# A change to a kernel

A Trainium2 kernel in raw Bass. Each change is traced through the code before it is run; then its result is given, and at the end why.

## The inputs

From the reference program:

~~~python
D_MODEL = 1024
BATCH = 1
SEQ = 256
DEPTH = 2
GRID_W = 64
CTX_LEN = 256
N_MIXERS = 2
N_HEADS = 16
HEAD_DIM = D_MODEL // N_HEADS
D_FF = 2816
CONV_WIDTH = 31
WIN_R = 8
WIN_C = 16
N_MOD = 9
N_CONV_LAYERS = (DEPTH + 1) // 2
N_NA_LAYERS = DEPTH // 2
RMS_EPS = 1e-6
LN_EPS = 1e-5
MASK_VALUE = -1e30
PLE_DIM = 256
R_HEADS = 4
R_DK = 64
R_DV = 128
R_CHUNK = 128
ROPE_BASE = 10000.0
M_HEADS = 4
M_DK = 64
M_DV = 128
M_CHUNK = 64
M_CONV = 4
AB_MIX = R_HEADS * R_DV + M_HEADS * M_DV
AB_SIZES = (R_HEADS * R_DK, R_HEADS * R_DK, R_HEADS * R_DV, R_HEADS * R_DV,
            M_HEADS * M_DK, M_HEADS * M_DK, M_HEADS * M_DV, M_HEADS * M_DV,
            M_HEADS, M_HEADS)
AB_COLS = sum(AB_SIZES)
N_KV_GROUPS = 2
HEAD_DIM_2 = 64
CMP_BLOCK = 32
CMP_STRIDE = 16
CMP_HIDDEN = 256
SLC_BLOCK = 64
N_SELECT = 16
WINDOW = 512
Q_BLOCK = 128
NSA_SIZES = (N_HEADS * HEAD_DIM_2,) + (N_KV_GROUPS * HEAD_DIM_2,) * 6 + (N_HEADS * 3,)
NSA_COLS = sum(NSA_SIZES)
FFN_CONV = 3
def setup_inputs(seed=0):
    out = dict(first_inputs(seed))
    for name, value in second_inputs(seed + 1).items():
        if name != "x":
            out[name + "_2"] = value
    return out
def setup_inputs(seed=0):
    import zlib
    import numpy as np
    out = dict(_drawn_inputs(seed))
    spreads = {}
    factors = {'conv_b_pw1': 8.0,
     'conv_b_dw': 4.378,
     'conv_ln_g': 3.309,
     'conv_ln_b': 8.0,
     'conv_b_pw2': 4.296,
     'na_b_qkv': 4.886,
     'na_rpb': 8.0,
     'na_b_o': 4.555,
     'ab_norm_g_2': 2.731,
     'ab_conv_b_2': 6.08,
     'ab_ret_norm_g_2': 7.4,
     'ab_ig_b_2': 200.0,
     'ab_m_norm_g_2': 8.0,
     'nsa_norm_g_2': 8.0,
     'nsa_q_norm_g_2': 8.0,
     'nsa_k_norm_g_2': 8.0,
     'nsa_cmp_pos_k_2': 8.0,
     'nsa_gate_b_2': 6.809,
     'ffn_norm_g_2': 3.084,
     'ffn_conv_b_2': 4.537,
     'ple_norm_g_2': 5.47,
     'ple_gate_norm_g_2': 8.0,
     'nsa_cmp_pos_v_2': 8.0}
    for name, (base, spread) in spreads.items():
        noise = np.random.default_rng([zlib.crc32(name.encode()), seed]).standard_normal(out[name].shape)
        drawn = base * np.exp(spread * noise) if base else spread * noise
        out[name] = jnp.asarray(drawn.astype(out[name].dtype))
    for name, factor in factors.items():
        out[name] = (out[name] * factor).astype(out[name].dtype)
    return out
~~~

## The kernel

This version passes the check below. Parts that the changes do not touch are left out, as marked.

~~~python
from contextlib import ExitStack
import numpy as np
import concourse.bass as bass
from concourse import mybir
F32 = mybir.dt.float32
F32R = mybir.dt.float32r
ALU = mybir.AluOpType
ACT = mybir.ActivationFunctionType
AX = mybir.AxisListType
P = 128
D = 1024
KC = D // P
T = 256
C = 256
F = 2816
FC = F // P
RAW = 6
SPLIT = 4
TILE = KC * P
GROUP = 8
GJ = GROUP + 4
BODY = 2 * GJ
LAST = 6
# ... lines 24 to 31 left out
CB = 31
MASKED = -1e30
NC_CMP = 15
PLE = 256
assert FC == 2 * GROUP + LAST and BODY % RAW == 0 and BODY % SPLIT == 0
FFN_JOBS = 2 * GJ + LAST + 4
class Stage:
    def __init__(self, w, j, m, part, a, q):
        self.w, self.j, self.m, self.part, self.a, self.q = w, j, m, part, a, q
def plan():
    stages, at = {}, [0] * 6
# ... lines 43 to 50 stand in the diff
        ("ffn4", ffn, 0, 0, FC, FC),
        ("ple_e0", (2, 4), 0, 2, 0, 0), ("ple_g0", (8, 4), 0, 0, 4, 0),
        ("nsa_in", (16, 8), 0, 0, 0, 0), ("nsa_mlp", (8, 2), 0, 0, 0, 0), ("nsa_out", (8, 4), 0, 0, 0, 0),
        ("ffn5", ffn, 0, 0, FC, FC),
        ("ple_e1", (2, 4), 0, 2, 0, 0), ("ple_g1", (8, 4), 0, 0, 4, 0),
    ):
        stages[name] = Stage(*at)
        at = [x + y for x, y in zip(at, (tiles, jobs, mods, parts, acts, hidden))]
    assert at[2] == 144
    return stages, at[0], at[1]
STAGES, NTILES, NJOBS = plan()
STOPS = {'ffn0': 'pw1', 'conv': 'ffn1', 'ffn2': 'na_qk', 'na': 'ffn3', 'first': 'ab_in', 'ab': 'ffn4', 'ffn4': 'ple_e0', 'ple0': 'nsa_in', 'nsa': 'ffn5'}
COLS = {}
_at = 0
for _name, _n in (
# ... lines 66 to 70 left out
    ("w2v", 2 * DH), ("ffn_norm_g", 2 * KC), ("ffn_conv_w", 2 * 3 * FC), ("ffn_conv_b", 2 * FC),
# ... lines 72 to 78 left out
for _name, _n in (
    ("ident", P), ("mean_all", P), ("ones", P), ("mean64", P), ("mean128", P), ("rot", P),
    ("cos", T), ("sin", T), ("causal", P), ("causal_t", P), ("decay", 4 * T), ("window", GRID),
# ... lines 82 to 86 left out
def build(nc, x_in, params, consts, cond, weights, mod_w, rpb, p_in, out, stop=None):
    ctx = ExitStack()
    with ctx:
# ... lines 90 to 96 left out
        X = sb("X", [P, KC, T + C])
# ... lines 98 to 101 left out
        with nc.sbuf_tensor("HDH", [P, GROUP, T + C], F32R) as HDH:
            with nc.sbuf_tensor("HDL", [P, GROUP, T + C], F32R) as HDL:
# ... lines 104 to 107 left out
        mod_ring = sb("mod_ring", [P, 2, TILE])
        CB = sb("CB", [P, 2, TILE])
# ... lines 110 to 130 left out
        def const(name, a=0, n=None):
            at, size = CONST[name]
            return con[:, at + a:at + a + (size - a if n is None else n)]
# ... lines 134 to 140 left out
        def both(k, at):
            ap = U[:, k, at:at + T]
            return bass.AP(ap.tensor, ap.offset, [ap.ap[0], [SEG, 2], [1, T]])
# ... lines 144 to 155 left out
        consts_in = sem("consts_in")
        x_loaded = sem("x_loaded")
        cond_in = sem("cond_in")
# ... lines 159 to 164 left out
        mod_done = sem("mod_done")
# ... lines 166 to 203 left out
        norm_no = {n: i for i, n in enumerate(
            ("ffn0", "conv", "ln", "ffn1", "ffn2", "na", "ffn3", "final",
             "ab", "ffn4", "e0", "pg0", "nsa", "ffn5", "e1", "pg1"))}
        summed = ("conv", "ffn1", "ffn2", "na", "ffn3", "final", "ffn4", "ffn5")
# ... lines 208 to 216 left out
        PIN = X[:, 0:4, T:2 * T]
# ... lines 218 to 240 left out
        ffn_conv_w = col("ffn_conv_w", 0, 6 * FC).rearrange("p (j f o) -> p j f o", j=6, o=1)
        ffn_conv_b = col("ffn_conv_b", 0, 2 * FC).rearrange("p (j f o) -> p j f o", j=2, o=1)
# ... lines 243 to 290 left out
        ngate_ready = sem("ngate_ready")
        pc_exp = sem("pc_exp")
        ns_ready = sem("ns_ready")
        ns_max = sem("ns_max")
        np_ready = sem("np_ready")
        ndg_ready = sem("ndg_ready")
        npt_ready = sem("npt_ready")
        npts_ready = sem("npts_ready")
        no_ready = sem("no_ready")
        no_out = sem("no_out")
# ... lines 301 to 310 stand in the diff
                    sp.wait_ge(w_lo, n - RAW + 1 + RAW * i)
# ... lines 312 to 318 stand in the diff
                for n in range(RAW):
                    load(RAW + n, i)
            for n in range(RAW * (laps + 1), total):
                load(n)
            if stop == "first":
                sp.wait_ge(x_normed, KC)
            else:
                sp.wait_ge(drained, NJOBS if stop is None else STAGES[STOPS[stop]].j)
            sp.dma_start(out, X[:, :, 0:T]).then_inc(out_sent, 16)
            sp.wait_ge(out_sent, 16)
# ... lines 329 to 331 left out
        def _(pe):
# ... lines 333 to 339 left out
            def job(j, w, n, src=None, ks=KC, norm=None, hidden=None, i=0):
# ... lines 341 to 344 left out
                for k in range(ks):
                    if norm is not None:
                        pe.wait_ge(h_hi, KC * split_no[norm] + k + 1)
                    if hidden is not None:
                        pe.wait_ge(hid_ready, hidden + k + 1 + GROUP * i)
# ... lines 350 to 353 left out
                for k in range(ks):
                    if norm is not None:
# ... lines 356 to 361 left out
            def token_job(j, w, n):
                W = [[part.rearrange("p (k m) n -> p k (m n)", k=4) for part in t] for t in tiles(w)]
                banks_free(j)
                for s in range(n):
                    ps = pair_banks(j)[s // 2][:, (s % 2) * 2 * P:(s % 2 + 1) * 2 * P]
                    t = slice(s * P, (s + 1) * P)
                    for k in range(KC):
                        for a, b in ((HNH, 0), (HNH, 1), (HNL, 0)):
                            mm = nc.tensor.matmul(ps, a[:, k, t], W[k // 4][b][:, k % 4, :],
                                                  start=(k == 0 and (a, b) == (HNH, 0)),
                                                  stop=(k == KC - 1 and a is HNL))
                mm.then_inc(tile_used, 2)
            def ffn(name, n):
                S = STAGES[name]
                with pe.Fori(0, 2) as i:
                    for k in range(GROUP):
                        job(S.j + k, S.w + 2 * k, n, norm=name, i=i)
                    for k in range(4):
                        job(S.j + GROUP + k, S.w + 2 * (GROUP + k), n, (HDH, HDL), hidden=S.q, i=i)
                j, w = S.j + 2 * GJ, S.w + 2 * BODY
                for k in range(LAST):
                    job(j + k, w + 2 * k, n)
                for k in range(4):
                    job(j + LAST + k, w + 2 * (LAST + k), n, (HDH, HDL), ks=LAST, hidden=S.q + 2 * GROUP)
            def stats(name, n):
                first = 0
                if name in summed:
                    first = KC - 2
# ... lines 390 to 392 left out
                for c in range(first, KC):
# ... lines 394 to 417 left out
            pe.wait_ge(consts_in, 16)
            stats("ffn0", T + C)
            ffn("ffn0", T + C)
            if stop == "ffn0": return
            stats("conv", T + C)
            S = STAGES["pw1"]
            for k in range(9):
                if k < 8:
                    job(S.j + k, S.w + 2 * k, T + C, norm="conv")
# ... lines 427 to 443 left out
            S = STAGES["pw2"]
            for k in range(4):
                job(S.j + k, S.w + 2 * k, T + C, norm="ln")
            if stop == "conv": return
            stats("ffn1", T + C)
            ffn("ffn1", T + C)
            stats("ffn2", T + C)
            ffn("ffn2", T + C)
            if stop == "ffn2": return
            stats("na", T + C)
            S = STAGES["na_qk"]
            for k in range(8):
                job(S.j + k, S.w + 2 * k, T if k < 4 else T + C, norm="na")
# ... lines 457 to 497 left out
            if stop == "na": return
            stats("ffn3", T)
            ffn("ffn3", T)
            stats("final", T)
            if stop == "first": return
# ... lines 503 to 584 left out
            ffn("ffn4", T)
# ... lines 586 to 699 left out
            ffn("ffn5", T)
            per_layer(1)
        @block.scalar
        def _(act):
# ... lines 704 to 717 left out
            def load_mod(m, i=0):
                if m >= 2:
                    act.wait_ge(mod_acc, m - 1 + 2 * GROUP * i)
                act.dma_start(mod_ring[:, m % 2, :], mod_w[m + 2 * GROUP * i, :, :])\
                    .then_inc(mod_landed[m % 2], 16)
            def squares(name, n, c, ready, src=X):
# ... lines 724 to 734 left out
            def last_jobs(name, n, w, ready, first=0):
                for k in range(first, 4):
# ... lines 737 to 742 left out
            def norm(name, n, ready, shift=None, src=X, eps="eps6"):
# ... lines 744 to 750 left out
                if name in scaled_no:
                    for c in range(KC):
                        act.wait_ge(scaled, KC * scaled_no[name] + c + 1)
                        if shift is None:
                            ins = nc.scalar.activation(HNH[:, c, 0:n], H32[:, c, 0:n], ACT.Copy)
                        else:
                            for s in range(n // T):
                                t = slice(s * T, (s + 1) * T)
                                ins = nc.scalar.activation(HNH[:, c, t], H32[:, c, t], ACT.Identity,
                                                           bias=shift[:, c, s:s + 1])
                        ins.then_inc(h_hi, 1)
            def x_from(name, per=1):
# ... lines 763 to 773 stand in the diff
                        if q + k >= 2:
                            act.wait_ge(hid_ready, q + k - 1 + GROUP * i)
                        g = (j + k) % 3
                        src = pair_banks(j + k)[0][:, 0:n]
                        if causal is None:
                            nc.scalar.activation(G[:, g, 0:n], src, ACT.Silu).then_inc(act_out, 1)
                        else:
                            f = f0 + k + GROUP * i
                            c = FC * causal + f0 + k + 1
                            nc.scalar.activation(G[:, g, 0:T], src, ACT.Identity,
                                                 scale=ffn_conv_w[:, 3 * causal + 2, f],
                                                 bias=ffn_conv_b[:, causal, f]).then_inc(act_out, 1)
                            act.wait_ge(conv_out, c + GROUP * i)
                            nc.scalar.activation(G[:, g, T:2 * T], G[:, g, 0:T], ACT.Gelu_apprx_tanh)\
                                .then_inc(gelu_out, 1)
                        feed(w + 2 * (k + 1), i)
                    if last and then is not None:
                        last_jobs(then, n, w + 2 * chunks, after(name), 1)
                    else:
                        for k in range(1, 4 if last else 5):
# ... lines 794 to 802 stand in the diff
            def per_layer(i):
                act.wait_ge(p_loaded, 16)
                pin = PIN[:, 2 * i:2 * i + 2, :]
                nc.scalar.activation(PSPLIT[0], pin, ACT.Copy).then_inc(p_hi, 1)
                feed(STAGES[f"ple_e{i}"].w)
                norm(f"e{i}", T, x_from(f"ple_e{i}", 2), src=E)
                act.wait_ge(x_normed, KC * plain_no[f"e{i}"] + 1)
                norm(f"pg{i}", T, after(f"ffn{4 + i}"))
                S = STAGES[f"ple_g{i}"]
                for k in range(4):
                    feed(S.w + 2 * k)
                    act.wait_ge(tile_used, S.w + 2 * k + 2)
                    act.wait_ge(drained, S.j + k - 1)
                    a, b = pair_banks(S.j + k)
                    g = (S.j + k) % 3
                    nc.scalar.activation(G[:, g, 0:T], a[:, 0:T], ACT.Sigmoid)
                    nc.scalar.activation(G[:, g, T:2 * T], b[:, 0:T], ACT.Sigmoid).then_inc(act_out, 1)
# ... lines 820 to 841 stand in the diff
                nc.scalar.activation(G[:, g, :], pair_banks(S.j + k)[1][:, :], ACT.Sigmoid,
                                     bias=col("b_pw1", KC + k)).then_inc(act_out, 1)
            norm("ln", T + C, lambda c: act.wait_ge(cv_centred, c + 1), src=CV, eps="eps5")
            for c in range(KC):
                act.wait_ge(cvn_ready, c + 1)
                link(nc.scalar.activation(CV[:, c, :], CV[:, c, :], ACT.Silu, scale=col("ln_g", c),
                                          bias=col("ln_b", c)))
                nc.scalar.activation(HNH[:, c, :], CV[:, c, :], ACT.Copy).then_inc(h_hi, 1)
# ... lines 850 to 858 stand in the diff
            feeds("na_v", 4)
            def exponentials(u):
                act.wait_ge(s_max, u + 1)
                if u >= 2:
                    act.wait_ge(pt_ready, u - 1)
                nc.scalar.activation(NP[:, u % 2, :], bank[u % 4][:, :], ACT.Exp, bias=NM[:, u:u + 1],
                                     accum_out=SUM[:, u:u + 1]).then_inc(p_ready, 1)
            def copy_transposed(u):
                h, t = u // 2, u % 2
# ... lines 868 to 881 left out
            last_jobs("ffn3", T, STAGES["na_o"].w, x_from("na_o", 2))
            if stop == "na": return
            norm("ffn3", T, x_from("na_o", 2), mod(1, 6))
            ffn("ffn3", T, then="final")
            norm("final", T, after("ffn3"))
            if stop == "first": return
# ... lines 888 to 929 left out
            ffn("ffn4", T, causal=0)
# ... lines 931 to 1000 left out
            ffn("ffn5", T, causal=1)
            per_layer(1)
        @block.vector
        def _(dve):
# ... lines 1005 to 1014 left out
            def lo(t, i=0):
                if t >= NTILES:
                    return
                dve.wait_ge(w_hi, t + 1 + BODY * i)
                nc.vector.tensor_tensor(wl[t % SPLIT][:, :], raw[t % RAW][:, :],
                                        wh[t % SPLIT][:, :].bitcast(F32), ALU.subtract).then_inc(w_lo, 1)
            def feed(w, i=0):
                lo(w + 2, i)
                lo(w + 3, i)
# ... lines 1024 to 1026 left out
            def norm(name, n, gains, src=X, dst=None, shift=None):
# ... lines 1028 to 1036 left out
                if not dst:
                    for c in range(KC):
                        dve.wait_ge(h_hi, KC * split_no[name] + c + 1)
                        if shift is None:
# ... lines 1041 to 1053 left out
            def mod_unit(m, i=0):
                per = 2 * GROUP * i
                dve.wait_ge(mod_landed[m % 2], 16 * (m // 2 + 1) + 16 * GROUP * i)
                if m >= 1:
                    dve.wait_ge(mod_done, m + per)
                nc.vector.tensor_tensor_reduce(junk[:, :], mod_ring[:, m % 2, :], CB[:, 0, :], 1.0, 0.0,
                                               ALU.mult, ALU.add, MA[:, m % 2, 0:1])
                nc.vector.tensor_tensor_reduce(mod_ring[:, m % 2, :], mod_ring[:, m % 2, :], CB[:, 1, :],
                                               1.0, 0.0, ALU.mult, ALU.add, MA[:, m % 2, 1:2])\
                    .then_inc(mod_acc, 1)
# ... lines 1064 to 1072 stand in the diff
                        A_, B_ = pair_banks(j + k)
                        dve.wait_ge(act_out, a + k + 1 + GROUP * i)
                        gg = G[:, g, 0:n]
                        if causal is not None:
                            c = FC * causal + f0 + k + 1
                            f = f0 + k + GROUP * i
                            nc.vector.scalar_tensor_tensor(
                                out=G[:, g, 1:T], in0=A_[:, 0:T - 1], scalar=ffn_conv_w[:, 3 * causal + 1, f],
                                in1=G[:, g, 1:T], op0=ALU.mult, op1=ALU.add).then_inc(tap_out, 1)
                            dve.wait_ge(tap_out, c + GROUP * i)
                            nc.vector.scalar_tensor_tensor(
                                out=G[:, g, 2:T], in0=A_[:, 0:T - 2], scalar=ffn_conv_w[:, 3 * causal, f],
                                in1=G[:, g, 2:T], op0=ALU.mult, op1=ALU.add).then_inc(conv_out, 1)
# ... lines 1086 to 1092 stand in the diff
                        (layer, nn), before = gate
                        if m is not None:
                            dve.wait_ge(mod_done, m + 2 * chunks + 2 * GROUP * i)
                        nc.vector.tensor_scalar(GT[:, :, :], mod(layer, nn), 0.5, None, ALU.mult)\
                            .then_inc(gt_ready, 1)
                        dve.wait_ge(gt_ready, before + 1 + i)
                    for k in range(4):
                        feed(w + 2 * (chunks + k), i)
                        dve.wait_ge(tile_used, w + 2 * (chunks + k) + 2 + BODY * i)
                        for f, ps in enumerate(pair_banks(j + chunks + k)):
                            c = 2 * k + f
                            for s in range(n // T):
                                t = slice(s * T, (s + 1) * T)
                                if gate is None:
                                    ins = nc.vector.tensor_tensor(X[:, c, t], X[:, c, t], ps[:, t], ALU.add)
                                else:
                                    ins = nc.vector.scalar_tensor_tensor(
                                        out=X[:, c, t], in0=ps[:, t], scalar=GT[:, c, s:s + 1],
# ... lines 1111 to 1119 stand in the diff
                    feed(S.w + 2 * k)
                    dve.wait_ge(tile_used, S.w + 2 * k + 2)
                    for f, ps in enumerate(pair_banks(S.j + k)):
                        c = 2 * k + f
                        for s in range(n // T):
                            t = slice(s * T, (s + 1) * T)
                            ins = nc.vector.tensor_scalar(ps[:, t], ps[:, t], col(bias, c),
                                                          mod(layer, 5)[:, c, s:s + 1], ALU.add, ALU.mult)
                        link(ins)
                        ins = nc.vector.tensor_tensor(X[:, c, 0:n], X[:, c, 0:n], ps[:, 0:n], ALU.add)
# ... lines 1130 to 1132 left out
            def drain_plain(name):
                S = STAGES[name]
                for k in range(4):
                    feed(S.w + 2 * k)
                    dve.wait_ge(tile_used, S.w + 2 * k + 2)
                    for f, ps in enumerate(pair_banks(S.j + k)):
                        c = 2 * k + f
                        ins = nc.vector.tensor_tensor(X[:, c, 0:T], X[:, c, 0:T], ps[:, 0:T], ALU.add)
                    ins.then_inc(drained, 1)
            def per_layer(i):
# ... lines 1143 to 1160 left out
                for k in range(4):
                    feed(S.w + 2 * k)
                    dve.wait_ge(act_out, S.a + k + 1)
                    g = G[:, (S.j + k) % 3, :].rearrange("p (f t) -> p f t", f=2)
                    link(nc.vector.tensor_tensor(g, g, E[:, 2 * k:2 * k + 2, :], ALU.mult))
                    nc.vector.tensor_tensor(X[:, 2 * k:2 * k + 2, 0:T], X[:, 2 * k:2 * k + 2, 0:T], g, ALU.add)\
                        .then_inc(drained, 1)
            dve.wait_ge(params_in, 16)
            def add_taps(k):
                dve.wait_ge(taps_done, TAPS_PE * (k + 1))
# ... lines 1171 to 1184 stand in the diff
            dve.wait_ge(h_lo, KC * (split_no["conv"] + 1))
            for s in range(3):
                nc.vector.memset(U[:, :, s * SEG:s * SEG + PAD], 0.0)
            S = STAGES["pw1"]
            for k in range(8):
                feed(S.w + 2 * k)
                dve.wait_ge(act_out, S.a + k + 1)
                nc.vector.scalar_tensor_tensor(
# ... lines 1193 to 1199 stand in the diff
                                             ALU.mult, ALU.add))
                for tap in range(1, TAPS - TAPS_PE):
                    link(nc.vector.scalar_tensor_tensor(
                        out=cv, in0=both(k, tap), scalar=col("w_dw", tap * KC + k), in1=cv,
                        op0=ALU.mult, op1=ALU.add))
                if k >= 1:
                    add_taps(k - 1)
            add_taps(KC - 1)
            dve.wait_ge(mu_ready, 1)
            for c in range(KC):
                nc.vector.tensor_tensor(CV[:, c, :], CV[:, c, :], bank[1][:, :], ALU.subtract)\
                    .then_inc(cv_centred, 1)
            dve.wait_ge(std_ready, norm_no["ln"] + 1)
            link(nc.vector.reciprocal(bank[1][:, :], STD[:, :]))
            for c in range(KC):
                nc.vector.tensor_tensor(CV[:, c, :], CV[:, c, :], bank[1][:, :], ALU.mult)\
                    .then_inc(cvn_ready, 1)
            for c in range(KC):
                dve.wait_ge(h_hi, KC * split_no["ln"] + c + 1)
                nc.vector.tensor_tensor(HNL[:, c, :], CV[:, c, :], HNH[:, c, :].bitcast(F32), ALU.subtract)\
# ... lines 1220 to 1234 stand in the diff
            S = STAGES["na_qk"]
            for k in range(8):
                feed(S.w + 2 * k)
                dve.wait_ge(tile_used, S.w + 2 * k + 2)
                for f, ps in enumerate(pair_banks(S.j + k)):
                    c = 2 * k + f
                    if k < 4:
                        ins = nc.vector.tensor_scalar(NQ[:, c, :], ps[:, 0:T], col("b_qkv", c), DH ** -0.5,
                                                      ALU.add, ALU.mult)
# ... lines 1244 to 1255 left out
            def maxima(u):
# ... lines 1257 to 1262 left out
                nc.vector.tensor_reduce(NM[:, u:u + 1], ps[:, :], AX.X, ALU.max, negate=True)\
# ... lines 1264 to 1278 left out
            for u in range(2 * H + 7):
                if u < 2 * H:
                    maxima(u)
                if 1 <= u <= 2 * H:
                    diagonal(u - 1)
                if 6 <= u <= 2 * H + 4 and u % 2 == 0:
                    copy_output((u - 6) // 2)
                if u >= 10 and u % 4 == 2:
                    split_output((u - 10) // 4)
            drain_biased("na_o", T, 1, "b_o")
# ... lines 1289 to 1295 stand in the diff
            dve.wait_ge(gate_step, 1)
            nc.vector.tensor_scalar(IG[0:4, :], bank[2][0:4, 0:T], cols[0:4, gb:gb + 1], None, ALU.add)
            nc.vector.tensor_scalar(XF[0:4, :], bank[3][0:4, 0:T], cols[0:4, gb + 1:gb + 2], None, ALU.add)\
                .then_inc(gate_step, 1)
            S = STAGES["ab_in"]
            nc.vector.memset(MPAD[:, :, 0:3], 0.0)
            for k in range(12):
                feed(S.w + 2 * k)
                if k == 3:
                    dve.wait_ge(gate_step, 3)
# ... lines 1306 to 1416 left out
            ffn("ffn4", T, causal=0)
# ... lines 1418 to 1423 left out
            for k in range(8):
                feed(S.w + 2 * k)
                dve.wait_ge(tile_used, S.w + 2 * k + 2)
                for f, ps in enumerate(pair_banks(S.j + k)):
                    if k in (4, 5):
                        pos = col("pos_k" if k == 4 else "pos_v", 0, 16)
                        for lp in range(2):
                            r = slice(DH * lp, DH * lp + DH)
                            rows = ps[r, lp:lp + 255]
                            rows = bass.AP(rows.tensor, rows.offset, [rows.ap[0], [2, 16], [16, NC_CMP]])
# ... lines 1434 to 1480 left out
            for t in range(2):
# ... lines 1482 to 1487 left out
                link(nc.vector.tensor_reduce(CM[:, t, :], pc, AX.X, ALU.max))
# ... lines 1489 to 1494 left out
            for t in range(2):
                pc = PC[:, t, :, 0:15]
                link(nc.vector.tensor_reduce(CM[:, t, :], pc, AX.X, ALU.add))
# ... lines 1498 to 1503 left out
            def nsa_maxima(u):
# ... lines 1505 to 1507 left out
                link(nc.vector.tensor_tensor(ps[:, :, t * P:(t + 1) * P], ps[:, :, t * P:(t + 1) * P],
                                             const("causal").unsqueeze(1).to_broadcast([P, 2, P]), ALU.add))
                nc.vector.tensor_reduce(NM[:, 2 * u:2 * u + 2], ps, AX.X, ALU.max, negate=True)\
# ... lines 1511 to 1540 left out
            ffn("ffn5", T, causal=1)
            per_layer(1)
        @block.gpsimd
        def _(pool):
            pool.wait_ge(consts_in, 16)
            def ffn(name, n, gelu=False):
                S = STAGES[name]
                a = T if gelu else 0
                def group(j, q, chunks, i=0):
                    for k in range(chunks):
                        src = G[:, (j + k) % 3, a:a + n]
                        pool.wait_ge(drained, j + k + 1 + GJ * i)
                        nc.gpsimd.tensor_tensor(HDH[:, k, 0:n], src, const("one").to_broadcast([P, n]),
                                                ALU.mult).then_inc(hid_hi, 1)
                        pool.wait_ge(hid_hi, q + k + 1 + GROUP * i)
                        nc.gpsimd.tensor_tensor(HDL[:, k, 0:n], src, HDH[:, k, 0:n].bitcast(F32),
                                                ALU.subtract).then_inc(hid_ready, 1)
                with pool.Fori(0, 2) as i:
                    group(S.j, S.q, GROUP, i)
                group(S.j + 2 * GJ, S.q + 2 * GROUP, LAST)
# ... lines 1561 to 1567 left out
            ffn("ffn0", T + C)
            if stop == "ffn0": return
            add_squares("conv", T + C)
# ... lines 1571 to 1576 left out
            if stop == "conv": return
            add_squares("ffn1", T + C)
            ffn("ffn1", T + C)
            add_squares("ffn2", T + C)
            ffn("ffn2", T + C)
            if stop == "ffn2": return
            add_squares("na", T + C)
# ... lines 1584 to 1596 left out
            if stop == "na": return
            add_squares("ffn3", T)
            ffn("ffn3", T)
# ... lines 1600 to 1602 left out
            if stop in ("ab", "first"):
# ... lines 1604 to 1606 left out
            ffn("ffn4", T, True)
            if stop in ("ffn4", "ple0", "nsa"): return
            add_squares("ffn5", T)
            ffn("ffn5", T, True)
# ... lines 1611 to 1621 left out
def weight_stream(a):
    def ffn(gate, up, down):
        parts, f = [], 0
        for n in (GROUP, GROUP, LAST):
            s = slice(f * P, (f + n) * P)
            parts += [alternate(tiles(gate[:, s]), tiles(up[:, s])), tiles(down[s])]
            f += n
        return parts
    def cffn(i):
        up = a["ffn_w_up_2"][i]
        return ffn(up[:, :F], up[:, F:], a["ffn_w_down_2"][i])
# ... lines 1633 to 1635 left out
    def first_ffn(i, j):
        return ffn(a["ffn_w_gate"][i, j], a["ffn_w_up"][i, j], a["ffn_w_down"][i, j])
    pw1 = a["conv_w_pw1"][0]
    parts = first_ffn(0, 0) + [alternate(tiles(pw1[:, :D]), tiles(pw1[:, D:])), tiles(a["conv_w_pw2"][0])]
    qkv = a["na_w_qkv"][0]
    parts += first_ffn(0, 1) + first_ffn(1, 0)
    parts += [tiles(qkv[:, :2 * D]), wide_tiles(qkv[:, 2 * D:]), tiles(a["na_w_o"][0])]
# ... lines 1643 to 1648 left out
    q = w[:, :1024].reshape(D, 2, 8, DH).transpose(0, 2, 1, 3).reshape(D, 1024)
    kc, vc, ks, vs, kw, vw = (w[:, 1024 + 128 * n:1152 + 128 * n] for n in range(6))
    def twice(m):
        return np.repeat(m.reshape(D, 2, 1, DH), 2, axis=2).reshape(D, 256)
# ... lines 1653 to 1656 left out
    wo = a["nsa_w_out_2"][0].reshape(2, 8, DH, D).transpose(1, 0, 2, 3).reshape(D, D)
# ... lines 1658 to 1687 left out
def constants():
# ... lines 1689 to 1707 left out
    by_name = {
        "ident": np.eye(P), "mean_all": np.full((P, P), 1 / D), "ones": np.ones((P, P)),
        "mean64": block64, "mean128": np.full((P, P), 1 / P), "rot": rot,
        "cos": np.cos(ang.astype(np.float64)), "sin": np.sin(ang.astype(np.float64)),
        "causal": np.where(p[None, :] <= p[:, None], 0.0, MASKED),
# ... lines 1713 to 1720 left out
def relative_bias(rpb):
    c, kc = np.arange(GRID)[:, None], np.arange(GRID)[None, :]
    col = np.clip(kc - c, -(CB // 2), CB // 2) + CB // 2
    rows = [rpb[:, 5 - r:11 - r][:, :, col].transpose(0, 2, 1, 3) for r in range(2)]
    return np.concatenate(rows, axis=1).reshape(H, P, 6 * GRID)
def kernel(stop=None, **a):
# ... lines 1727 to 1730 left out
    arrays = {
        "x_in": tokens.reshape(T + C, KC, P).transpose(2, 1, 0),
        "params": parameters(a),
        "consts": constants(),
        "cond": np.stack([a["c"][0], a["c_ctx"]]),
        "weights": weight_stream(a),
        "mod_w": a["mod_w"].transpose(0, 2, 1).reshape(-1, P, D),
# ... lines 1738 to 1747 left out
    return got.transpose(2, 1, 0).reshape(1, T, D)
~~~

## The check

Each version is built for the chip and then run in the instruction-level simulator with its race detector on. The run must end, and the outputs must be finite and agree with the reference within bounds. A version can fail by a data race, a semaphore race, a deadlock, NaN or inf, wrong values, a read of memory that it has not written, or a refusal by the build. The simulator fills memory that was never written with NaN and refuses most reads of bytes that still belong to an earlier tile.

## Change 1, to the kernel above

~~~diff
--- before.py
+++ after.py
@@ -43,8 +43,8 @@
     ffn = (2 * FFN_JOBS, FFN_JOBS)
     for name, (tiles, jobs), mods, parts, acts, hidden in (
         ("mod", (0, 0), 16, 0, 0, 0), ("ffn0", ffn, 44, 0, FC, FC),
-        ("pw1", (16, 8), 8, 0, 8, 0), ("pw2", (8, 4), 0, 0, 0, 0),
-        ("ffn1", ffn, 44, 0, FC, FC), ("ffn2", ffn, 32, 0, FC, FC),
+        ("pw1", (16, 8), 4, 0, 8, 0), ("pw2", (8, 4), 0, 0, 0, 0),
+        ("ffn1", ffn, 44, 0, FC, FC), ("ffn2", ffn, 36, 0, FC, FC),
         ("na_qk", (16, 8), 0, 0, 0, 0), ("na_v", (8, 4), 0, 0, 0, 0), ("na_o", (8, 4), 0, 0, 0, 0),
         ("ffn3", ffn, 0, 0, FC, FC),
         ("ab_in", (24, 12), 0, 0, 0, 0), ("ab_out", (8, 4), 0, 0, 0, 0),
@@ -301,10 +301,11 @@
         block = ctx.enter_context(nc.Block())
         @block.sync
         def _(sp):
+            sp.dma_start(CB[:, :, :], bass.AP(cond.tensor, cond.offset, [[0, P], [1, 2 * D]])
+                         .rearrange("p (s d) -> p s d", s=2)).then_inc(cond_in, 16)
             sp.dma_start(cols[:, :], params).then_inc(params_in, 16)
             sp.dma_start(con[:, :], consts).then_inc(consts_in, 16)
-            sp.dma_start(CB[:, :, :], bass.AP(cond.tensor, cond.offset, [[0, P], [1, 2 * D]])
-                         .rearrange("p (s d) -> p s d", s=2)).then_inc(cond_in, 16)
+            sp.dma_start(X[:, :, :], x_in).then_inc(x_loaded, 16)
             def load(n, i=0, first=False):
                 slot = n % RAW
                 if not first:
@@ -312,7 +313,6 @@
                 sp.dma_start(raw[slot][:, :], weights[n + RAW * i, :, :]).then_inc(landed[slot], 16)
             for n in range(RAW):
                 load(n, first=True)
-            sp.dma_start(X[:, :, :], x_in).then_inc(x_loaded, 16)
             total = NTILES if stop is None else STAGES[STOPS[stop]].w + 2
             laps = (total - RAW) // RAW
             with sp.Fori(0, laps) as i:
@@ -763,11 +763,11 @@
                 return lambda c: act.wait_ge(drained, STAGES[name].j + c // per + 1)
             def after(name):
                 return lambda c: act.wait_ge(drained, STAGES[name].j + FFN_JOBS - 4 + c // 2 + 1)
-            def ffn(name, n, mods=0, causal=None, then=None):
+            def ffn(name, n, mods=None, causal=None, then=None):
                 S = STAGES[name]
-                def group(j, w, a, q, m, chunks, f0, i=0, last=False):
+                def group(j, w, a, q, m, chunks, f0, i=0, last=False, units=2 * GROUP):
                     for k in range(chunks):
-                        if m is not None:
+                        if m is not None and 2 * k < units:
                             load_mod(m + 2 * k, i)
                             load_mod(m + 2 * k + 1, i)
                         act.wait_ge(tile_used, w + 2 * k + 2 + BODY * i)
@@ -794,9 +794,9 @@
                             feed(w + 2 * (chunks + k), i)
                 feed(S.w)
                 with act.Fori(0, 2) as i:
-                    group(S.j, S.w, S.a, S.q, S.m if mods else None, GROUP, 0, i)
+                    group(S.j, S.w, S.a, S.q, S.m if mods is not None else None, GROUP, 0, i)
                 group(S.j + 2 * GJ, S.w + 2 * BODY, S.a + 2 * GROUP, S.q + 2 * GROUP,
-                      S.m + 4 * GROUP if mods == 3 else None, LAST, 2 * GROUP, last=True)
+                      S.m + 4 * GROUP if mods else None, LAST, 2 * GROUP, last=True, units=mods)
             def feeds(name, jobs):
                 for k in range(jobs):
                     feed(STAGES[name].w + 2 * k)
@@ -820,22 +820,25 @@
             def split_output(c, ready):
                 act.wait_ge(*ready)
                 nc.scalar.activation(HNH[:, c, 0:T], O32[:, c, :], ACT.Copy).then_inc(o_hi, 1)
+            load_mod(0)
+            load_mod(1)
             act.wait_ge(params_in, 16)
             act.wait_ge(cond_in, 16)
             nc.scalar.activation(CB[:, :, :], CB[:, :, :], ACT.Silu).then_inc(cond_ready, 1)
+            act.wait_ge(consts_in, 16)
+            for m in range(2, 8):
+                load_mod(m)
             hi(0)
             hi(1)
-            act.wait_ge(consts_in, 16)
-            for m in range(8):
-                load_mod(m)
             norm("ffn0", T + C, lambda c: (act.wait_ge(x_loaded, 16), load_mod(8 + c)), mod(0, 0))
-            ffn("ffn0", T + C, 3, then="conv")
+            ffn("ffn0", T + C, 12, then="conv")
             if stop == "ffn0": return
             norm("conv", T + C, after("ffn0"), mod(0, 3))
             S = STAGES["pw1"]
             for k in range(8):
                 feed(S.w + 2 * k)
-                load_mod(S.m + k)
+                if k < 4:
+                    load_mod(S.m + k)
                 act.wait_ge(tile_used, S.w + 2 * k + 2)
                 act.wait_ge(drained, S.j + k - 1)
                 g = (S.j + k) % 3
@@ -850,9 +853,9 @@
             last_jobs("ffn1", T + C, STAGES["pw2"].w, x_from("pw2", 2))
             if stop == "conv": return
             norm("ffn1", T + C, x_from("pw2", 2), mod(0, 6))
-            ffn("ffn1", T + C, 3, then="ffn2")
+            ffn("ffn1", T + C, 12, then="ffn2")
             norm("ffn2", T + C, after("ffn1"), mod(1, 0))
-            ffn("ffn2", T + C, 2, then="na")
+            ffn("ffn2", T + C, 4, then="na")
             if stop == "ffn2": return
             norm("na", T + C, after("ffn2"), mod(1, 3))
             feeds("na_qk", 8)
@@ -1064,9 +1067,9 @@
                 dve.wait_ge(mod_acc, m + 1 + per)
                 nc.vector.tensor_tensor(MOD[:, m + per, :], MA[:, m % 2, :], MODB[:, m + per, :], ALU.add)\
                     .then_inc(mod_done, 1)
-            def ffn(name, n, mods=0, gate=None, causal=None):
+            def ffn(name, n, mods=None, gate=None, causal=None):
                 S = STAGES[name]
-                def group(j, w, a, q, m, chunks, f0, i=0, first=True):
+                def group(j, w, a, q, m, chunks, f0, i=0, first=True, units=2 * GROUP):
                     for k in range(chunks):
                         feed(w + 2 * k, i)
                         g = (j + k) % 3
@@ -1086,7 +1089,7 @@
                             dve.wait_ge(gelu_out, c + GROUP * i)
                             gg = G[:, g, T:2 * T]
                         nc.vector.tensor_tensor(gg, gg, B_[:, 0:n], ALU.mult).then_inc(drained, 1)
-                        if m is not None:
+                        if m is not None and 2 * k < units:
                             mod_unit(m + 2 * k, i)
                             mod_unit(m + 2 * k + 1, i)
                     if gate is not None and first:
@@ -1111,9 +1114,9 @@
                                         in1=X[:, c, t], op0=ALU.mult, op1=ALU.add)
                         ins.then_inc(drained, 1)
                 with dve.Fori(0, 2) as i:
-                    group(S.j, S.w, S.a, S.q, S.m if mods else None, GROUP, 0, i)
+                    group(S.j, S.w, S.a, S.q, S.m if mods is not None else None, GROUP, 0, i)
                 group(S.j + 2 * GJ, S.w + 2 * BODY, S.a + 2 * GROUP, S.q + 2 * GROUP,
-                      S.m + 4 * GROUP if mods == 3 else None, LAST, 2 * GROUP, first=False)
+                      S.m + 4 * GROUP if mods else None, LAST, 2 * GROUP, first=False, units=mods)
             def drain_biased(name, n, layer, bias):
                 S = STAGES[name]
                 for k in range(4):
@@ -1171,14 +1174,14 @@
                 nc.vector.tensor_tensor(CV[:, k, :], CV[:, k, :], bank[k % 2][:, :], ALU.add)\
                     .then_inc(cv_ready, 1)
             dve.wait_ge(cond_ready, 1)
-            lo(0)
-            lo(1)
             for m in range(16):
                 mod_unit(m)
+                if m in (9, 10):
+                    lo(m - 9)
             dve.wait_ge(mod_done, 16)
             gain("ffn0", 0, 1, 0)
             norm("ffn0", T + C, by_mod, shift=mod(0, 0))
-            ffn("ffn0", T + C, 3, ((0, 2), 0))
+            ffn("ffn0", T + C, 12, ((0, 2), 0))
             if stop == "ffn0": return
             gain("conv", 0, 4, 1)
             norm("conv", T + C, by_mod, shift=mod(0, 3))
@@ -1193,7 +1196,8 @@
                     out=both(k, PAD), in0=pair_banks(S.j + k)[0][:, :].rearrange("p (s t) -> p s t", s=2),
                     scalar=col("b_pw1", k), in1=G[:, (S.j + k) % 3, :].rearrange("p (s t) -> p s t", s=2),
                     op0=ALU.add, op1=ALU.mult).then_inc(drained, 1)
-                mod_unit(S.m + k)
+                if k < 4:
+                    mod_unit(S.m + k)
                 dve.wait_ge(drained, S.j + k + 1)
                 cv = CV[:, k, :].rearrange("p (s t) -> p s t", s=2)
                 link(nc.vector.tensor_scalar(cv, both(k, 0), col("w_dw", k), col("b_dw", k),
@@ -1220,15 +1224,15 @@
                     .then_inc(h_lo, 1)
             drain_biased("pw2", T + C, 0, "b_pw2")
             if stop == "conv": return
-            dve.wait_ge(mod_done, 68)
+            dve.wait_ge(mod_done, STAGES["ffn1"].m)
             gain("ffn1", 0, 7, 2)
             norm("ffn1", T + C, by_mod, shift=mod(0, 6))
-            ffn("ffn1", T + C, 3, ((0, 8), 2))
+            ffn("ffn1", T + C, 12, ((0, 8), 2))
             gain("ffn2", 1, 1, 3)
             norm("ffn2", T + C, by_mod, shift=mod(1, 0))
-            ffn("ffn2", T + C, 2, ((1, 2), 4))
+            ffn("ffn2", T + C, 4, ((1, 2), 4))
             if stop == "ffn2": return
-            dve.wait_ge(mod_done, 144)
+            dve.wait_ge(mod_done, STAGES["na_qk"].m)
             gain("na", 1, 4, 4)
             norm("na", T + C, by_mod, shift=mod(1, 3))
             dve.wait_ge(h_lo, KC * (split_no["na"] + 1))
@@ -1289,7 +1293,7 @@
             if stop == "na": return
             gain("ffn3", 1, 7, 5)
             norm("ffn3", T, by_mod, shift=mod(1, 6))
-            ffn("ffn3", T, 0, ((1, 8), 6))
+            ffn("ffn3", T, None, ((1, 8), 6))
             norm("final", T, lambda c, s: col("final_g", c), dst=X)
             if stop == "first": return
             norm("ab", T, lambda c, s: col("ab_norm_g", c))
~~~

### Trace

1. The diff, hunk by hunk.
- `plan()`: the mod counts of pw1 go 8→4 and of ffn2 32→36.
- sync: the CB load comes first; the `X` load moves ahead of the six raw loads.
- act `ffn`: `mods` now defaults to None and is passed as `units`, a limit on loads in the last group; `mod_ring`, `mod_landed`.
- act start: `load_mod(0)`, `load_mod(1)` come before all waits; loads 2..7 come before `hi(0)`, `hi(1)`.
- act pw1: loads only for k < 4. The ffn calls pass 12, 12, 4.
- dve `ffn`: the same limit for `mod_unit`.
- dve start: `lo(0)`, `lo(1)` move after units 9 and 10.
- dve pw1: units only for k < 4.
- dve waits: `mod_done` 68 becomes `STAGES["ffn1"].m`, and 144 becomes `STAGES["na_qk"].m`; ffn3 passes None.

2. Stage offsets. "mod" has 16, so ffn0.m = 16; +44 gives pw1.m = 60; +4 gives ffn1.m = 64; +44 gives ffn2.m = 108; +36 gives na_qk.m = 144. `assert at[2] == 144` holds. Tiles, jobs, parts and hidden counts are unchanged.

3. Do the issued units match those offsets? ffn0: the loop covers 16 + 2k and +1, with +16 on the second trip: 16..31 and 32..47. The last group starts at 16 + 32 = 48 with `units` = 12, so 2k < 12 for k = 0..5: 48..59. pw1 covers 60..63. ffn1 covers 64..95, then 96..107. ffn2 covers 108..139, then base 140 with units 4: k = 0, 1 give 140..143. Every unit appears once, in order, on both act and dve.

4. Can `2 * k < units` compare with None? For ffn3, ffn4 and ffn5 `mods` is None, and `m` is None in both groups: `S.m if mods is not None else None`, and `S.m + 4 * GROUP if mods else None`. The test `m is not None and ...` short-circuits. The loop group keeps `units=2 * GROUP` = 16, true for k up to 7. In ffn3's gate, `if m is not None` skips the wait, as passing 0 did before.

5. Ring parity and counts. The stage starts 16, 60, 64, 108 and the last-group starts 48, 96, 140 are all even, so slots alternate. The landed wait for m = 60 is 16 * 31, which is right: even units 0..60 number 31. On the second loop trip 16 * GROUP adds eight loads per parity, matching 16 units. For m = 143 it is 16 * 72, and odd units 1..143 number 72. `load_mod(140)` waits `mod_acc` ≥ 139, so unit 138 has released slot 0. Only one DMA per slot semaphore is in flight, since load m needs accumulation of m-2, which itself followed that slot's landing.

6. Are modulation values ready before use? Each of the nine vectors in a layer is eight units, 72 per layer. `gain("ffn1", 0, 7, 2)` needs 56..63 and its shift 48..55; the wait is now 64, precisely enough. The old 68 was pw1's former end. The ffn1 gate (0, 8) needs 64..71 and waits 64 + 16 = 80. conv's gain (0, 4) needs 32..39 and its shift fewer; unit 59 has waited `mod_done` ≥ 59. pw2 uses (0, 5), units 40..47, already done. ffn2's gain and shift use 72..95; unit 107 waited `mod_done` ≥ 107. Gate (1, 2) is 88..95. na and later need up to 143, and the wait is 144. No value is read early.

7. Could the start deadlock? act: loads 0 and 1 have no wait. Silu on `CB` needs `params_in` and `cond_in`, both DMAs issued by sync with no wait. Then `load_mod(2)` needs `mod_acc` ≥ 1, which dve gives after `cond_ready` and landing of slot 0. `load_mod(7)` needs 6, from unit 5, whose load came earlier. Then `hi(0)`, `hi(1)` run. The norm's ready callback issues 8 + c. dve passes unit 9 (c = 1) and calls `lo(0)`, waiting `w_hi` ≥ 1, which `hi(0)` gives ahead of norm. `lo(1)` after unit 10 needs `w_hi` ≥ 2, likewise issued earlier. Closed on printed lines.

8. Does anything earlier need `w_lo`? sync's next load, of slot 0, waits `w_lo` ≥ 1, but the `X` load now precedes even the first raw loads, so `x_loaded` cannot hang on it. PE starts with `stats("ffn0")`, before any weight job. The inner lines of `squares` and act `norm` are left out; neither printed callback waits on weights.

9. Memory at the start. `mod_ring` is an `sb` allocation with no printed earlier user. `CB` is written by DMA, waited through `cond_in`, then Silu'd in place; dve waits `cond_ready`. MODB and its parameter source are covered by dve's `params_in` wait. `consts_in` is still waited before norm. The DMA page of the Trainium skill says DMAs on one queue are not ordered in completion; each of sync's loads here carries its own semaphore, and the printed waits on `params_in`, `cond_in`, `consts_in` and `x_loaded` all stay.

10. `lo` between mod units. `lo(0)` writes `wl[0]` and reads `raw[0]`, `wh[0]`; it shares nothing with `MA`, `junk` or `mod_ring`. Unit 10 still waits `mod_done` ≥ 10 before reusing `junk`, and its `mod_acc` wait precedes the read of `MA`.

11. Removed pw1 units 4..7: do their waits close another hazard? The U read keeps `dve.wait_ge(drained, S.j + k + 1)`. CV steps are chained by `link`. G slot reuse on act keeps `drained` ≥ S.j + k - 1, past job k-3. PSUM reads keep `act_out`, `tile_used`. Nothing printed relied on `mod_acc` there. act's `load_mod(63)` at k = 3 needs `mod_acc` ≥ 62, unit 61, at dve k = 1, whose job act has already fed.

12. New late units 140..143 in ffn2's last group. dve issues them at k = 0, 1, before the four down drains that `after("ffn2")` waits for. act loads 142 and 143 at k = 1, needing `mod_acc` ≥ 141 and 142: units 140 and 141 from dve k = 0, which needs act_out from k = 0 only. No cycle. Whether na buffers share `mod_ring` or `junk` stands in lines left out.

13. The riskiest access is `gain("ffn1", 0, 7, 2)` reading unit 63 under the lowered wait, closed by `mod_done` ≥ 64. The other candidate, `lo(0)` behind unit 9, closes on act's order. No fault follows from the printed lines; the forecast is a pass.

Verdict before the run: it passes the check (chance of passing: 91 in 100).

### Result

The version passed the check.

## Why change 1 passed

A near version failed with a data race:

~~~text
RaceCondition: Single-core race (core 0)
WRITE(mod_ring) without proper synchronization with prior op WRITE(mod_ring) that updates mod_landed0 to 560, but this WRITE only waited on mod_landed0 >= 544. Both are SDMA packets (numbered per (queue, engine) ring, over the whole run, in the order their producers registered them): prior is packets on HWDGE queue of Activation (qActDynamicHW) engines 0,1,2,3,4,5,6,7,8,9,10,11,12,13,14,15 (#68 on engine 0); current is packets on HWDGE queue of Activation (qActDynamicHW) engines 0,1,2,3,4,5,6,7,8,9,10,11,12,13,14,15 (#70 on engine 0): same ring (engine 0), but no packet from #68 up to (not inc [cut]
[cut]
~~~

From that version to this one (the hunks that bear on the fault; 10 others are left out):

~~~diff
--- before.py
+++ after.py
@@ -838,5 +838,6 @@
             for k in range(8):
                 feed(S.w + 2 * k)
-                load_mod(S.m + k)
+                if k < 4:
+                    load_mod(S.m + k)
                 act.wait_ge(tile_used, S.w + 2 * k + 2)
                 act.wait_ge(drained, S.j + k - 1)
@@ -1196,5 +1197,6 @@
                     scalar=col("b_pw1", k), in1=G[:, (S.j + k) % 3, :].rearrange("p (s t) -> p s t", s=2),
                     op0=ALU.add, op1=ALU.mult).then_inc(drained, 1)
-                mod_unit(S.m + k)
+                if k < 4:
+                    mod_unit(S.m + k)
                 dve.wait_ge(drained, S.j + k + 1)
                 cv = CV[:, k, :].rearrange("p (s t) -> p s t", s=2)
~~~

The easiest thing to break was the one running count behind `load_mod`: its wait `mod_acc >= m - 1` frees a ring slot only if every unit is issued once, in order. With pw1 cut to 4 units in `plan()`, ffn1 starts at 64, and `if k < 4:` on both engines limits pw1 to 60..63. The `units` limits give 48..59 and 96..107 in the last groups of ffn0 and ffn1 (ffn1's were 100..111 before), and 140..143 in ffn2's last group, so the sequence is 0..143 without repeat.

The near version kept unguarded `load_mod(S.m + k)` and `mod_unit(S.m + k)`. pw1 then ran 60..67 and ffn1 began again at 64. Even units 0..66 are 34 loads, 544 on `mod_landed0`; the repeated 64 is the 35th, 560. The next even load, 66, waited only `mod_acc >= 65`, already met by the 68 units before, whose last even landing wait was 544. So the repeat's write was still unordered against it. The message gives exactly 560 and 544; it names no unit, but its packets #68 and #70 fit loads 64 and 66 of ffn1, if each load is one packet on engine 0 counted from 0: loads 0..67 come before them.

The deciding rule comes from the code's waits and the message: a slot's next write must be ordered behind its previous write's landing.

On a chip. No chip run of this version is shown, and a pass in the simulator leaves that open.

The trace in hindsight. The forecast was right. Step 3 decided it, by listing every unit once, and step 5 by deriving that load m follows the landing of m-2; those are the properties whose loss the near run shows. Step 12 is false in "needs act_out from k=0 only": dve's k = 0 also waits `w_hi` through `feed(w)`, and unit 140 waits `mod_landed[0]` at 16 * 71 and `mod_done` at 140. The first two come from earlier act work and `mod_done` from dve's own earlier units, so no cycle follows. Step 6 is false in "ffn2's gain and shift use 72..95": `mod(1, 0)` and the gain's vector 1 are 72..87, and 88..95 is the gate; the wait covers both. Step 7's "Closed on printed lines" claims too much, since the bodies of `hi` and of act's `squares` and part of `norm` are left out. Step 8 rested on left-out lines of `squares` and `norm`, step 9 on MODB's unprinted definition, and step 12 left open whether na buffers share `mod_ring` or `junk`; the pass settles these for the simulator. Step 13 named `gain("ffn1", 0, 7, 2)` as riskiest; its count of 64 is right.

To carry over. When units numbered by one running count are moved between stages, list the numbers each stage issues on both engines and check that none repeats or is skipped, because the ring's `mod_acc` and `mod_landed` waits take the unit number as the count.
